# A change to a kernel

A Trainium2 kernel in raw Bass. Each change is traced through the code before it is run; then its result is given, and at the end why.

## The inputs

From the reference program:

~~~python
D_MODEL = 1024
BATCH = 1
SEQ = 512
DEPTH = 1
N_HEADS = 8
HEAD_DIM = 64
V_DIM = 2 * HEAD_DIM
QK_WIDTH = N_HEADS * 2 * HEAD_DIM
ATTN_WIDTH = N_HEADS * V_DIM
Q_BLOCK = 128
SSM_WIDTH = D_MODEL // 2
SSM_GROUP = 16
SSM_GROUPS = SSM_WIDTH // SSM_GROUP
SSM_STATE = 64
DT_MIN = 1e-3
DT_MAX = 1e-1
D_FF = 4 * D_MODEL
N_BUCKETS = 32
MAX_DISTANCE = 128
EPS = 1e-6
IN_WIDTH = 2 * QK_WIDTH + ATTN_WIDTH + SSM_WIDTH + 2 * D_MODEL
SPLITS = [QK_WIDTH, 2 * QK_WIDTH, 2 * QK_WIDTH + ATTN_WIDTH,
          2 * QK_WIDTH + ATTN_WIDTH + SSM_WIDTH,
          2 * QK_WIDTH + ATTN_WIDTH + SSM_WIDTH + D_MODEL]
kernel_name = 'hybrid_diffattn_s5_gated_block'
~~~

The reference program's inputs, by name, type and shape:

~~~text
x: float32 [1, 512, 1024]
g_mix: float32 [1, 1024]
w_in: float32 [1, 1024, 5632]
lambda_q1: float32 [1, 64]
lambda_k1: float32 [1, 64]
lambda_q2: float32 [1, 64]
lambda_k2: float32 [1, 64]
subln_g: float32 [1, 128]
rel_bias: float32 [32, 8]
ssm_a_re: float32 [1, 32, 64]
ssm_a_im: float32 [1, 32, 64]
ssm_log_dt: float32 [1, 32]
ssm_b_re: float32 [1, 32, 64, 16]
ssm_b_im: float32 [1, 32, 64, 16]
ssm_c_re: float32 [1, 32, 16, 64]
ssm_c_im: float32 [1, 32, 16, 64]
ssm_d: float32 [1, 512]
w_glu: float32 [1, 512, 2048]
w_out: float32 [1, 1024, 1024]
g_mlp: float32 [1, 1024]
w1: float32 [1, 1024, 4096]
w2: float32 [1, 4096, 1024]
g_final: float32 [1024]
~~~

## The kernel

This version passes the check below. Parts that the changes do not touch are left out, as marked.

~~~python
import math
from contextlib import ExitStack
import numpy as np
import concourse.bass as bass
from concourse import mybir
from concourse.alu_op_type import AluOpType as ALU
ACT = mybir.ActivationFunctionType
F32 = mybir.dt.float32
F32R = mybir.dt.float32r
P = 128
SEQ, D_MODEL = 512, 1024
N_HEADS, HEAD_DIM, V_DIM = 8, 64, 128
SSM_WIDTH, SSM_GROUP, SSM_GROUPS, SSM_STATE = 512, 16, 32, 64
# ... lines 14 to 18 left out
TOK = SEQ // P
KT = D_MODEL // P
UT = SSM_WIDTH // P
PAIRS = SSM_GROUPS // 2
CHUNK = 8
CHUNKS = SEQ // CHUNK
# ... lines 25 to 28 left out
RING = 4
U_SSM, U_V, U_GA, U_QK, U_GS, U_GLU, U_OUT, U_MLP = 0, 4, 12, 20, 36, 44, 52, 60
U_BT, U_TAPS, U_DRIVE = 10, 13, 15
CHUNKS_FF, UPS, TILES = 4, 8, 4
# ... lines 33 to 40 left out
B_SCORE, B_WT, B_O, B_QK, B_Y, B_S, B_T = 0, 2, 3, 4, 7, 4, 4
# ... lines 42 to 49 left out
def build(nc, x, g_mix, w_in, lambda_q1, lambda_k1, lambda_q2, lambda_k2, subln_g, rel_bias,
# ... lines 51 to 54 left out
    at = {"next": base}
    def sb(name, shape, dt=F32, offset=None):
        size = 4 * int(np.prod(shape[1:]))
        if offset is None:
            offset = at["next"]
            at["next"] += (size + 31) // 32 * 32
        at[name] = offset
        return nc.alloc_sbuf_tensor_at(name, list(shape), dt, offset=offset)
    def sem(name):
        return ctx.enter_context(nc.semaphore(name))
    ident = sb("ident", [P, P])
    hT_hi = sb("hT_hi", [P, KT, SEQ], F32R)
    hT_lo = sb("hT_lo", [P, KT, SEQ], F32R)
    raw = sb("raw", [P, RING, 1024])
    w_hi = sb("w_hi", [P, RING, 1024], F32R)
    w_lo = sb("w_lo", [P, RING, 1024], F32R)
    mixA = sb("mixA", [P, TOK, D_MODEL])
# ... lines 72 to 77 left out
    S = sb("S", [P, 2, PAIRS, CHUNKS])
# ... lines 79 to 89 left out
    cols = sb("cols", [P, 2 * KT + UT])
# ... lines 91 to 95 left out
    rstd2 = sb("rstd2", [P, TOK])
# ... lines 97 to 102 left out
    osq = sb("osq", [P, V_DIM])
# ... lines 104 to 113 left out
    cols_nat = sb("cols_nat", [2 * KT + UT, P], offset=pt + 23552)
# ... lines 115 to 121 left out
    BL = sb("BL", [P, PAIRS, 2, CHUNK, SSM_GROUP], offset=at["mixA"])
# ... lines 123 to 137 left out
    yg = sb("yg", [P, UT, SEQ], offset=at["CL"])
    mixS = sb("mixS", [P, TOK, D_MODEL], offset=at["V"])
    gT_hi = sb("gT_hi", [P, UT, SEQ], F32R, offset=at["qT"])
    gT_lo = sb("gT_lo", [P, UT, SEQ], F32R, offset=at["bias"])
    zt = sb("zt", [P, 2, SEQ], offset=at["Pm"] + 4096)
    x2 = sb("x2", [P, TOK, D_MODEL], offset=at["BT"])
    raw2 = sb("raw2", [P, RING, 1024], offset=at["u_sb"])
    T1_w = sb("T1_w", [P, 2, 1024], offset=at["UTc"])
    xg = sb("xg", [P, TOK, 512], offset=at["UTc"])
# ... lines 147 to 154 stand in the diff
    whole = sb("whole", [P, 2, SEQ], offset=at["CL"] + 12288)
    junk = sb("junk", [P, 512], offset=at["wT"])
    rows_rstd = sb("rows_rstd", [P, SEQ], offset=at["wT"] + 2048)
    ps = ctx.enter_context(nc.psum_tensor("ps", [P, 8, 512], F32))
    g1_col, g2_col, d_col = cols[:, 0:KT], cols[:, KT:2 * KT], cols[:, 2 * KT:2 * KT + UT]
    u_dram = nc.dram_tensor("u_dram", [SEQ, SSM_WIDTH], F32, kind="Internal").ap()
    y_dram = nc.dram_tensor("y_dram", [SEQ, SSM_WIDTH], F32, kind="Internal").ap()
    taps_dram = nc.dram_tensor("taps_dram", [SSM_WIDTH, TAPS * SSM_GROUP], F32, kind="Internal").ap()
    frow_dram = nc.dram_tensor("frow_dram", [N_HEADS, SKEW, BIAS_W], F32, kind="Internal").ap()
    x_in = [sem(f"x_in{t}") for t in range(TOK)]; cols_in = sem("cols_in"); x_again = sem("x_again")
    out_stored = sem("out_stored")
    raw2_in = [sem(f"raw2_in{i}") for i in range(RING)]
# ... lines 167 to 173 stand in the diff
    w_hi_done = sem("w_hi_done"); w_lo_done = sem("w_lo_done"); unit_used = sem("unit_used")
    ident_set = sem("ident_set"); tiles_set = sem("tiles_set")
    x_squared = sem("x_squared"); x_sq = sem("x_sq"); ms_sum = sem("ms_sum")
    scale_ready = sem("scale_ready"); x_rt = sem("x_rt"); x_rstd = sem("x_rstd"); x_scaled = sem("x_scaled")
    turned = sem("turned"); hT_hi_done = sem("hT_hi_done"); hT_lo_done = sem("hT_lo_done")
    u_ready = sem("u_ready"); u_copied = sem("u_copied")
    nat_ready = sem("nat_ready"); nat_copied = sem("nat_copied"); nat_added = sem("nat_added")
    gates_done = sem("gates_done"); zt_used = sem("zt_used")
    cols_turned = sem("cols_turned"); cols_copied = sem("cols_copied")
    prep = sem("prep"); lam_dots = sem("lam_dots"); args_ready = sem("args_ready")
    prm_ready = sem("prm_ready"); prm_copied = sem("prm_copied"); prep_act = sem("prep_act")
    prm_turned = sem("prm_turned")
    bb_done = sem("bb_done"); bb_spread = sem("bb_spread"); spread_set = sem("spread_set"); c_turned = sem("c_turned"); c_packed = sem("c_packed")
    u_stored = sem("u_stored"); u_loaded = sem("u_loaded"); u_paired = sem("u_paired"); ut_turned = sem("ut_turned"); ut_copied = sem("ut_copied")
    BL_done = sem("BL_done"); bt_turned = sem("bt_turned"); bt_copied = sem("bt_copied"); CL_done = sem("CL_done")
    taps_mm = sem("taps_mm"); taps_set = sem("taps_set"); taps_stored = sem("taps_stored"); toep_in = sem("toep_in")
    drive_mm = sem("drive_mm"); drive_read = sem("drive_read"); states_done = sem("states_done")
    CL_kept = sem("CL_kept"); CL_crossed = sem("CL_crossed"); S_turned = sem("S_turned")
    y_mm = sem("y_mm"); y_copied = sem("y_copied"); y_stored = sem("y_stored"); y_loaded = sem("y_loaded"); y_ordered = sem("y_ordered")
    y_turned = sem("y_turned"); gelu_done = sem("gelu_done")
    gT_hi_done = sem("gT_hi_done"); gT_lo_done = sem("gT_lo_done")
    qk_copied = sem("qk_copied")
    score_ready = sem("score_ready"); score_read = sem("score_read"); nmax_ready = sem("nmax_ready")
    exp_done = sem("exp_done"); att_step = sem("att_step"); wT_ready = sem("wT_ready")
    wT_copied = sem("wT_copied"); pv_done = sem("pv_done"); o_squared = sem("o_squared")
    o_gated = sem("o_gated"); rsub_step = sem("rsub_step"); mixed_done = sem("mixed_done")
    f_relu = sem("f_relu"); f_hi_done = sem("f_hi_done")
    f_sq = sem("f_sq"); f_lo_done = sem("f_lo_done"); out_ready = sem("out_ready"); gained = sem("gained")
    rows_gained = sem("rows_gained"); last_gained = sem("last_gained"); row2_ready = sem("row2_ready"); out_ready_hi = sem("out_ready_hi")
# ... lines 203 to 207 left out
    def unit_source(u):
        if u < U_V:
            return row_unit(w_in, 256 * u, COL_U)
        if u < U_GA:
            return row_unit(w_in, 256 * ((u - U_V) % 4), COL_V + 512 * ((u - U_V) // 4))
# ... lines 213 to 232 left out
    def raw_slot(m):
        return raw[:, m, :] if m < RING else raw2[:, m - RING, :]
    def raw_pair(m):
        return raw[:, 2 * m:2 * m + 2, :] if m < 2 else raw2[:, 2 * m - 4:2 * m - 2, :]
    B11, B12, B22, B21 = (raw_pair(m) for m in range(4))
    def raw_landed(eng, c, m, down):
        if m < RING:
            eng.wait_ge(raw_in[m], 16 * (U_MLP // RING + 2 * c + down + 1))
        else:
            eng.wait_ge(raw2_in[m - RING], 16 * (2 * c + down + 1))
# ... lines 243 to 262 left out
    def last_unit(c):
        if c < 2:
            return U_V + 4 * c + 3
# ... lines 266 to 286 left out
    def wait_rows(eng, c, t):
        if t < TOK - 1:
            eng.wait_ge(nat_ready, (TOK - 1) * c + t + 1)
        else:
            eng.wait_ge(unit_used, last_unit(c) + 1)
    @block.sync
    def _(sp):
        for t in range(TOK):
            sp.dma_start(mixA[:, t, :], x[0, P * t:P * t + P, :]).then_inc(x_in[t], 16)
        def load_raw(u):
            if u >= RING:
                sp.wait_ge(w_lo_done, u - RING + 1)
            dst = raw[:, u % RING, :]
            src = unit_source(u)
            sp.dma_start(dst.rearrange("p (k n) -> p k n", k=src.shape[1]), src).then_inc(raw_in[u % RING], 16)
        def load_bias(h):
            if h >= 2:
                sp.wait_ge(score_read, 2 * TOK * (h - 1))
            else:
                sp.wait_ge(taps_mm, 1)
                sp.wait_ge(frow_done, 16)
            for p0 in range(0, P, SKEW):
                src = bass.AP(frow_dram.tensor, h * SKEW * BIAS_W + P - 1 - p0, [[BIAS_W - 1, SKEW], [1, SEQ]])
                sp.dma_start(bias[p0:p0 + SKEW, h % 2, :], src).then_inc(bias_in[h % 2], 16)
        for u in range(RING):
            load_raw(u)
        for src, dst in ((ssm_log_dt[0].rearrange("(i two) -> i two", two=2), dtt[:, 0, :]),
                         (ssm_a_re[0].rearrange("(i two) s -> i (two s)", two=2), prm[:, 0, :]),
                         (ssm_a_im[0].rearrange("(i two) s -> i (two s)", two=2), prm[:, 1, :])):
            sp.dma_start(dst, src).then_inc(prm_in, 16)
        for src, dst in ((bass.AP(subln_g.tensor, 0, [[0, P], [1, V_DIM]]), gsub[:, :]),
# ... lines 318 to 328 left out
            sp.dma_start(dst, src).then_inc(consts_in, 16)
        def load_u():
            sp.wait_ge(u_stored, 16)
            for g2 in range(2):
                src = bass.AP(u_dram.tensor, 256 * g2, [[CHUNK * SSM_WIDTH, CHUNKS], [SSM_WIDTH, CHUNK], [1, 256]])
                dst = u_nat[64 * g2:64 * g2 + 64, :, :, :].rearrange("p t i h -> p t (i h)")
                sp.dma_start(dst, src).then_inc(u_loaded, 16)
# ... lines 336 to 355 left out
        def move_y():
            sp.wait_ge(y_copied, UT)
            for g2 in range(2):
                dst = bass.AP(y_dram.tensor, 256 * g2, [[CHUNK * SSM_WIDTH, CHUNKS], [SSM_WIDTH, CHUNK], [1, 256]])
                src = y_sb[64 * g2:64 * g2 + 64, :, :, :].rearrange("p t i h -> p t (i h)")
                sp.dma_start(dst, src).then_inc(y_stored, 16)
# ... lines 362 to 364 left out
        for u in range(RING, U_MLP):
            load_raw(u)
            if u == U_V + 5:
# ... lines 368 to 385 left out
            if u == U_OUT:
# ... lines 387 to 389 left out
                sp.dma_start(gfin[:, :], bass.AP(g_final.tensor, 0, [[0, P], [1, D_MODEL]])).then_inc(gfin_in, 16)
        def load_block(m, src):
            landed = raw_in[m] if m < RING else raw2_in[m - RING]
            sp.dma_start(raw_slot(m).rearrange("p (k n) -> p k n", k=src.shape[1]), src).then_inc(landed, 16)
        for c in range(CHUNKS_FF):
            for n in range(UPS):
                if c == 0 and n < RING:
                    sp.wait_ge(w_lo_done, U_MLP + n - RING + 1)
                elif c == 0:
                    sp.wait_ge(y_turned, UT)
                else:
                    sp.wait_ge(t4_sum, 16 * c)
                    sp.wait_ge(w_lo_done, product_unit(c - 1, (2, 4, 5, 6)[n // 2], n % 2) + 1)
                load_block(n, up_source(c, n))
            if c:
                sp.wait_ge(w_lo_done, product_unit(c - 1, 3, 1) + 1)
            for i in range(2):
                sp.dma_start(T1_w[:, i, :].rearrange("p (k n) -> p k n", k=2), down_source(c, i)).then_inc(t1_in, 16)
            for m in range(UPS):
                sp.wait_ge(w_lo_done, up_unit(c, m) + 1)
# ... lines 410 to 421 left out
    def half_cols(t, which):
        h = last_half(t) if which else 1 - last_half(t)
        return slice(512 * h, 512 * h + 512)
    def gain_rows(eng, mult, t, done):
        eng.wait_ge(plus_done, PLUS * LAST_FF + 7 + t)
        mult(xg[:, t, :], x2[:, t, half_cols(t, 1)], gfin[:, half_cols(t, 1)], ALU.mult).then_inc(done, 1)
    @block.gpsimd
    def _(pool):
        nc.gpsimd.memset(ident[:, :], 0.0).then_inc(ident_set, 1)
        nc.gpsimd.memset(eps_t[:, :], EPS).then_inc(tiles_set, 1)
        nc.gpsimd.memset(halfpi[:, :], math.pi / 2).then_inc(tiles_set, 1)
        pool.wait_ge(ident_set, 1)
        nc.gpsimd.affine_select(out=ident[:, :], in_=ident[:, :], compare_op=ALU.not_equal, fill=1.0,
# ... lines 435 to 441 stand in the diff
        pool.wait_ge(prm_turned, 1)
        pool.wait_ge(bb_done, 2)
        nc.gpsimd.memset(bbd[:, :, :, :], 0.0).then_inc(spread_set, 1)
        nc.gpsimd.memset(taps[:, :, 0:TAPS * SSM_GROUP - P], 0.0).then_inc(spread_set, 1)
        pool.wait_ge(u_loaded, 32)
        nc.gpsimd.tensor_copy(u_pairs[:, :, :, :], u_nat[:, :, :, :].rearrange("p t i h -> p i t h")).then_inc(u_paired, 1)
        pool.wait_ge(y_loaded, 16)
        for t in range(TOK):
            nc.gpsimd.tensor_copy(y_rows[:, t, :, :, :].rearrange("p i g h -> p g i h"),
                                  y_nat[:, t, :].rearrange("p (g i h) -> p g i h", g=2, i=PAIRS)).then_inc(y_ordered, 1)
        for c in range(CHUNKS_FF):
            pool.wait_ge(t1_in, 32 * (c + 1))
            for i in range(2):
                nc.gpsimd.dma_start(T1_w[:, i, :].rearrange("p (k n) -> p k n", k=2), down_source(c, 2 + i),
                                    accum_op=ALU.add).then_inc(t1_sum, 16)
            for i in range(2):
                raw_landed(pool, c, 2 + i, 1)
                nc.gpsimd.dma_start(raw_slot(2 + i).rearrange("p (k n) -> p k n", k=2), down_source(c, 4 + i),
                                    accum_op=ALU.add).then_inc(t3_sum, 16)
            pool.wait_ge(t3_sum, 32 * (c + 1))
            pool.wait_ge(w_lo_done, product_unit(c, 0, 1) + 1)
            nc.gpsimd.dma_start(B11, B12, accum_op=ALU.add).then_inc(t2_sum, 16)
# ... lines 464 to 466 left out
            pool.wait_ge(w_lo_done, product_unit(c, 1, 1) + 1)
            nc.gpsimd.dma_start(B21, B11, accum_op=ALU.add).then_inc(t4_sum, 16)
        pool.wait_ge(gfin_in, 16)
# ... lines 470 to 475 left out
        for t in range(2):
            pool.wait_ge(p7_joined, t + 1)
            pool.wait_ge(plus_done, PLUS * (LAST_FF - 1) + 9 + t)
            nc.gpsimd.tensor_tensor(x2[:, 2 + t, 0:512], x2[:, 2 + t, 0:512], whole[:, t, :],
                                    ALU.add).then_inc(c21_joined, 1)
# ... lines 481 to 483 left out
    def _(act):
# ... lines 485 to 487 left out
        nc.scalar.activation(osq[:, 0:1], eps_t[:, :], ACT.Sqrt)
        for src, dst in ((col(g_mix[0]), cols_nat[0:KT, :]), (col(g_mlp[0]), cols_nat[KT:2 * KT, :]),
                         (col(ssm_d[0]), cols_nat[2 * KT:, :])):
            act.dma_start(dst, src).then_inc(cols_in, 16)
        for t in range(TOK):
            act.wait_ge(x_in[t], 16)
            nc.scalar.activation(V[:, t, :], mixA[:, t, :], ACT.Square,
# ... lines 495 to 499 left out
        nc.scalar.activation(cols[:, :], ps[:, turn_bank(0, KT - 1), 0:2 * KT + UT],
                             ACT.Identity).then_inc(cols_copied, 1)
        def split_hi(u):
            if u >= N_UNITS:
                return
            act.wait_ge(raw_in[u % RING], 16 * (u // RING + 1))
            if u >= RING:
                act.wait_ge(unit_used, u - RING + 1)
            nc.scalar.activation(w_hi[:, u % RING, :], raw[:, u % RING, :], ACT.Identity).then_inc(w_hi_done, 1)
        def turn_hi(g, k, gain):
            act.wait_ge(turned, KT * g + k + 1)
            kw = {} if gain is None else {"scale": gain[:, k:k + 1]}
            nc.scalar.activation(hT_hi[:, k, :], ps[:, turn_bank(g, k), :], ACT.Identity, **kw).then_inc(hT_hi_done, 1)
        split_hi(0)
        act.wait_ge(cols_copied, 1)
        for k in range(KT):
            turn_hi(0, k, g1_col)
            if k == 2:
                split_hi(1)
        for u in range(U_SSM, U_V):
            split_hi(u + 2)
            if u == 0:
                act.wait_ge(prm_in, 16 * N_PRM)
# ... lines 523 to 532 left out
        for t in range(TOK):
            if t < TOK - 1:
                act.wait_ge(u_ready, t + 1)
            else:
                act.wait_ge(unit_used, U_V)
            nc.scalar.activation(u_sb[:, t, :].rearrange("p (g i h) -> p i g h", g=2, i=PAIRS),
                                 ps[:, B_S + t, :].rearrange("p (i g h) -> p i g h", g=2, i=PAIRS),
# ... lines 540 to 542 left out
        def copy_c():
            for ri in range(2):
                act.wait_ge(c_turned, ri + 1)
                for g2 in range(2):
                    rows = slice(64 * g2, 64 * g2 + 64)
# ... lines 548 to 554 left out
        def keep_cl():
            act.wait_ge(CL_done, 2)
            for g2 in range(2):
                rows = slice(64 * g2, 64 * g2 + 64)
                nc.scalar.activation(CLx[rows, g2, :, :], CL[rows, g2, :, 1:CHUNK + 1, :].rearrange("p i t h -> p i (t h)"),
                                     ACT.Identity).then_inc(CL_kept, 1)
        def copy_bt(ri):
            for n in range(UT):
                act.wait_ge(bt_turned, UT * ri + n + 1)
                nc.scalar.activation(BT[:, 4 * n:4 * n + 4, ri, :],
                                     ps[:, B_S + n, :].rearrange("p (i s) -> p i s", i=4),
                                     ACT.Identity).then_inc(bt_copied, 1)
        for u in range(U_V, U_QK):
            split_hi(u + 2)
            c, last = (u - U_V) // 4, (u - U_V) % 4 == 3
            if u == U_V + 2:
# ... lines 571 to 573 left out
            if u == U_V + 4:
# ... lines 575 to 581 left out
            if last:
                for t in range(TOK):
# ... lines 584 to 587 left out
                    else:
                        if c == 2:
                            act.wait_ge(bt_turned, 2 * UT)
                        nc.scalar.activation(mixA[:, t, 512 * (c - 2):512 * (c - 1)], ps[:, t, :], ACT.Tanh,
                                             scale=0.5).then_inc(nat_copied, 1)
        def copy_qk(v):
# ... lines 594 to 600 left out
            dst = (qT, kT)[v % 2][:, h % 2, :]
            nc.scalar.activation(dst, ps[:, qk_bank(v), :], ACT.Identity,
# ... lines 603 to 621 left out
        def square_o(h):
            act.wait_ge(pv_done, TOK * (h + 1))
            for i in range(TOK):
# ... lines 625 to 627 left out
                nc.scalar.activation(osq[:, :], ps[:, B_O, P * i:P * i + P], ACT.Square,
# ... lines 629 to 714 left out
        def step_hi(g, src):
            act.wait_ge(unit_used, U_MLP + g - RING + 1)
            nc.scalar.activation(w_hi[:, g % RING, :], src, ACT.Identity).then_inc(w_hi_done, 1)
# ... lines 718 to 750 left out
        act.wait_ge(rstd_spread, 1)
# ... lines 752 to 764 left out
        for c in range(CHUNKS_FF):
            for n in range(UPS):
# ... lines 767 to 771 left out
                if c == 0 and n == 1:
                    continue
# ... lines 774 to 778 left out
            for j in range(PRODUCTS):
                if j == 0:
# ... lines 781 to 785 left out
                    continue
# ... lines 787 to 815 left out
    def _(dve):
# ... lines 817 to 822 left out
        TT, TS, STT = nc.vector.tensor_tensor, nc.vector.tensor_scalar, nc.vector.scalar_tensor_tensor
        def turn_lo(g, k, gain):
            dve.wait_ge(hT_hi_done, KT * g + k + 1)
            src, hi = ps[:, turn_bank(g, k), :], hT_hi[:, k, :].bitcast(F32)
            if gain is None:
                ins = TT(hT_lo[:, k, :], src, hi, ALU.subtract)
            else:
                ins = STT(out=hT_lo[:, k, :], in0=src, scalar=gain[:, k:k + 1], in1=hi,
                          op0=ALU.mult, op1=ALU.subtract)
            ins.then_inc(hT_lo_done, 1)
        for t in range(TOK):
            dve.wait_ge(x_rt, t + 1)
# ... lines 835 to 842 stand in the diff
        lo_next = [U_V]
        def split_lo(n=1):
            for _ in range(n):
                u = lo_next[0]
                lo_next[0] += 1
                if u == U_V:
                    dve.wait_ge(w_lo_done, U_V)
                dve.wait_ge(w_hi_done, u + 1)
                TT(w_lo[:, u % RING, :], raw[:, u % RING, :], w_hi[:, u % RING, :].bitcast(F32),
                   ALU.subtract).then_inc(w_lo_done, 1)
# ... lines 853 to 862 left out
        dve.wait_ge(consts_in, 16 * N_CONST)
# ... lines 864 to 866 left out
        for j in range(2):
            nc.vector.tensor_reduce(nlam[:, j:j + 1], lamv[:, j, 0, :], mybir.AxisListType.X,
                                    ALU.add).then_inc(lam_dots, 1)
        link(TS(gsub[:, :], gsub[:, :], (1.0 - LAM_INIT) * 0.5, None, ALU.mult))
# ... lines 871 to 874 left out
        link(TS(prow(TURNS), prow(TH), 1.0 / (2 * math.pi), BIG, ALU.mult, ALU.add))
        settle()
        link(TS(prow(TURNS), prow(TURNS), -BIG, None, ALU.add))
        settle()
        link(STT(out=prow(RED), in0=prow(TURNS), scalar=-C1, in1=prow(TH), op0=ALU.mult, op1=ALU.add))
        settle()
        link(STT(out=prow(RED), in0=prow(TURNS), scalar=-C2, in1=prow(RED), op0=ALU.mult, op1=ALU.add))
        settle()
        link(STT(out=prow(RED), in0=prow(TURNS), scalar=-C3, in1=prow(RED), op0=ALU.mult, op1=ALU.add))
        settle()
        TS(prow(RED), prow(RED), 3.1415925, -3.1415925, ALU.min, ALU.max).then_inc(args_ready, 1)
        dve.wait_ge(args_ready, 2)
        STT(out=prow(ABS), in0=prow(RED), scalar=-1.0, in1=prow(RED), op0=ALU.mult,
# ... lines 888 to 892 left out
        link(TT(prow(DEN), prow(T0), prow(T1), ALU.add))
# ... lines 894 to 899 left out
        link(TS(prow(LR), prow(LR), -1.0, None, ALU.add))
# ... lines 901 to 904 left out
        link(TT(prow(CR), prow(T0), prow(T1), ALU.add))
# ... lines 906 to 909 left out
        link(TT(prow(CI), prow(T0), prow(T1), ALU.subtract))
# ... lines 911 to 920 left out
        TS(frow[:, 0:512], ps[0:N_HEADS, 5, :], 1.0, None, ALU.mult).then_inc(frow_out, 1)
        TS(frow[:, 512:BIAS_W], ps[0:N_HEADS, 6, 0:BIAS_W - 512], 0.0, MASKED, ALU.mult, ALU.add).then_inc(frow_out, 1)
        link(TT(nlam[:, 0:1], nlam[:, 3:4], nlam[:, 2:3], ALU.subtract))
        settle()
        link(TS(nlam[:, 0:1], nlam[:, 0:1], -LAM_INIT, None, ALU.add))
# ... lines 926 to 934 left out
        TT(Bb[:, 0, :, :], bt[:, 0, :, :], bt[:, 1, :, :], ALU.subtract).then_inc(bb_done, 1)
        TT(Bb[:, 1, :, :], bt[:, 2, :, :], bt[:, 3, :, :], ALU.add).then_inc(bb_done, 1)
        def times(out_re, out_im, a_re, a_im, b_re, b_im, n):
# ... lines 938 to 943 left out
            link(TT(out_re, t[0], t[1], ALU.subtract))
            link(TT(out_im, t[2], t[3], ALU.add))
# ... lines 946 to 958 left out
        dve.wait_ge(turned, KT)
# ... lines 960 to 968 left out
        TT(BL[:, :, 0, :, :], BL[:, :, 0, :, :], bl_t[:, 0, :, :, :], ALU.subtract).then_inc(BL_done, 1)
# ... lines 970 to 973 left out
        TT(BL[:, :, 1, :, :], BL[:, :, 1, :, :], bl_t[:, 1, :, :, :], ALU.add).then_inc(BL_done, 1)
        dve.wait_ge(spread_set, 2)
        for ri in range(2):
            for g2 in range(2):
                rows, cols = slice(64 * g2, 64 * g2 + 64), slice(16 * g2, 16 * g2 + 16)
                TS(bbd[rows, ri, :, cols], Bb[rows, ri, :, :], 1.0, None, ALU.mult).then_inc(bb_spread, 1)
# ... lines 980 to 991 left out
        link(TT(CL[:, 0, :, :, :], CL[:, 0, :, :, :], cl_t[:, :, :, :], ALU.subtract))
# ... lines 993 to 997 left out
        STT(out=CL[:, 1, :, :, :], in0=CL[:, 1, :, :, :], scalar=-1.0, in1=cl_t[:, :, :, :],
            op0=ALU.mult, op1=ALU.subtract).then_inc(CL_done, 2)
        split_lo()
        link(TT(mag8[:, 0, :], M_MAG, M_MAG, ALU.mult))
        link(nc.vector.tensor_reduce(eye16[:, :], ident[:, :].rearrange("p (j h) -> p h j", h=SSM_GROUP),
                                     mybir.AxisListType.X, ALU.add))
        s_re, s_im = M_COS, M_SIN
        for lv in range(3):
            link(TT(pwt[:, 0, 0, :], s_re, s_re, ALU.mult))
            link(TT(pwt[:, 1, 0, :], s_im, s_im, ALU.mult))
            link(STT(out=pw[:, lv % 2, 1, :], in0=s_re, scalar=2.0, in1=s_im, op0=ALU.mult, op1=ALU.mult))
            settle()
            link(TT(pw[:, lv % 2, 0, :], pwt[:, 0, 0, :], pwt[:, 1, 0, :], ALU.subtract))
# ... lines 1011 to 1022 left out
        for lv in range(levels):
# ... lines 1024 to 1033 left out
            link(STT(out=q_im, in0=p_re, scalar=2.0, in1=p_im, op0=ALU.mult, op1=ALU.mult))
            settle()
            link(TT(E_re[:, :, n:2 * n], a, b, ALU.subtract))
            link(TT(q_re, pwt[:, 0, 0, :], pwt[:, 1, 0, :], ALU.subtract))
# ... lines 1038 to 1041 left out
            link(TT(E_im[:, :, n:2 * n], a, b, ALU.add))
# ... lines 1043 to 1047 left out
        TS(taps[:, :, own:], ps[:, B_S, :].rearrange("p (b n) -> p b n", b=UT), 1.0, None, ALU.mult).then_inc(taps_set, UT)
        dve.wait_ge(taps_set, UT)
        for b in range(UT):
            at0 = taps[:, b, own:own + SSM_GROUP]
            STT(out=at0, in0=eye16[:, :], scalar=d_col[:, b:b + 1], in1=at0, op0=ALU.mult,
                op1=ALU.add).then_inc(taps_set, 1)
        split_lo()
        dve.wait_ge(drive_mm, 2)
        flat = "p i c -> p (i c)"
        er, ei = E_re[:, :, :].rearrange(flat), E_im[:, :, :].rearrange(flat)
        in_re = ps[:, B_S:B_S + 2, :].rearrange("p b n -> p (b n)")
        in_im = ps[:, B_S + 2:B_S + 4, :].rearrange("p b n -> p (b n)")
# ... lines 1060 to 1083 left out
        TT(S[:, 0, :, 1:], chunks(t[0]), chunks(t[2]), ALU.subtract).then_inc(states_done, 1)
        settle()
        TT(S[:, 1, :, 1:], chunks(t[1]), chunks(t[3]), ALU.add).then_inc(states_done, 1)
        def gate_a(c):
            for t in range(TOK):
                dve.wait_ge(nat_copied, TOK * (2 + c) + t + 1)
                g = mixA[:, t, 512 * c:512 * c + 512].rearrange("p (h v) -> p h v", v=V_DIM)
                STT(out=g, in0=g, scalar=1.0, in1=gsub[:, :].unsqueeze(1).to_broadcast([P, 4, V_DIM]),
                    op0=ALU.add, op1=ALU.mult).then_inc(gates_done, 1)
# ... lines 1093 to 1096 left out
        def pre(n):
# ... lines 1098 to 1103 left out
            for m in range(2):
                nc.vector.tensor_tensor_reduce(
                    out=Pm[:, n % 2, m, 0:L], in0=ps[:, score_bank(n, m), 0:L],
                    in1=bias[:, h % 2, SEQ - L:SEQ], scale=1.0, scalar=-3e38,
                    op0=ALU.add, op1=ALU.max, accum_out=mx[:, n % 2, m:m + 1]).then_inc(score_read, 1)
            dve.wait_ge(score_read, 2 * n + 2)
            TS(nmx[:, n % 2, :], mx[:, n % 2, :], -1.0, None, ALU.mult).then_inc(nmax_ready, 1)
        def post(n):
# ... lines 1112 to 1115 left out
            STT(out=cfac[:, n % 2, :], in0=rinv[:, n % 8, 1:2], scalar=sums[:, n % 2, 0:1], in1=nlam[:, 0:1],
                op0=ALU.mult, op1=ALU.mult).then_inc(att_step, 1)
            dve.wait_ge(att_step, 3 * n + 2)
            STT(out=Pm[:, n % 2, 0, 0:L], in0=Pm[:, n % 2, 1, 0:L], scalar=cfac[:, n % 2, :],
                in1=Pm[:, n % 2, 0, 0:L], op0=ALU.mult, op1=ALU.add).then_inc(att_step, 1)
        def gate_o(h):
            dve.wait_ge(o_squared, TOK * (h + 1))
            for i in range(TOK):
                n = TOK * h + i
                g = mixA[:, i, V_DIM * h:V_DIM * h + V_DIM]
                STT(out=g, in0=ps[:, B_O, P * i:P * i + P], scalar=rinv[:, n % 8, 0:1], in1=g,
# ... lines 1127 to 1143 left out
        def gate_s(c):
            for t in range(TOK):
                dve.wait_ge(nat_copied, TOK * (4 + c) + t + 1)
                g = mixS[:, t, 512 * c:512 * c + 512]
                TS(g, g, 0.25, 0.25, ALU.mult, ALU.add).then_inc(gates_done, 1)
        gate_s(0)
        split_lo_to(U_GS + 7)
        for k in range(UT):
            dve.wait_ge(gT_hi_done, k + 1)
            TT(gT_lo[:, k, :], yg[:, k, :], gT_hi[:, k, :].bitcast(F32), ALU.subtract).then_inc(gT_lo_done, 1)
        split_lo_to(U_GLU + 2)
        gate_s(1)
        for half in range(2):
            cols = slice(512 * half, 512 * half + 512)
            split_lo_to(U_GLU + 4 * half + 3)
            for t in range(TOK):
# ... lines 1160 to 1162 left out
                STT(out=mixS[:, t, cols], in0=zt[:, n % 2, :], scalar=1.0, in1=mixS[:, t, cols],
                    op0=ALU.add, op1=ALU.mult).then_inc(zt_used, 1)
# ... lines 1165 to 1167 left out
            if half:
                for k in range(0, 4):
                    turn_lo(1, k, None)
# ... lines 1171 to 1179 left out
            for t in range(TOK):
                dve.wait_ge(nat_added, TOK * half + t + 1)
                for h in range(4 * half, 4 * half + 4):
                    hc = slice(V_DIM * h, V_DIM * h + V_DIM)
                    STT(out=mixA[:, t, hc], in0=mixA[:, t, hc], scalar=rsub[:, t, h:h + 1], in1=mixS[:, t, hc],
                        op0=ALU.mult, op1=ALU.add).then_inc(mixed_done, 1)
                if t == 1:
                    split_lo()
        for k in range(4, 8):
            turn_lo(1, k, None)
        dve.wait_ge(x_again, 16 * TOK)
        def add_chunk(c, index):
            for t in range(TOK):
                wait_rows(dve, c, t)
                cols = slice(512 * (c % 2), 512 * (c % 2) + 512)
                TT(x2[:, t, cols], x2[:, t, cols], ps[:, t, :], ALU.add).then_inc(nat_added, 1)
# ... lines 1196 to 1198 left out
        for k in range(0, 4):
            turn_lo(2, k, g2_col)
        split_lo_to(U_OUT + 10)
        add_chunk(11, 3)
        for k in range(4, 8):
            turn_lo(2, k, g2_col)
        def step_lo(g, src):
            dve.wait_ge(w_hi_done, U_MLP + g + 1)
            TT(w_lo[:, g % RING, :], src, w_hi[:, g % RING, :].bitcast(F32), ALU.subtract).then_inc(w_lo_done, 1)
# ... lines 1208 to 1212 left out
        def relu_f(c, n):
            dve.wait_ge(unit_used, up_unit(c, n) + 1)
            dve.wait_ge(f_sq, max(0, UPS * c + n - 1))
            STT(out=fr[:, n % 2, :], in0=ps[:, up_bank(c, n), :], scalar=0.0, in1=rows_rstd[:, :],
                op0=ALU.max, op1=ALU.mult).then_inc(f_relu, 1)
        def f_lo(c, n):
            q, b = n // 2, (n // 2) % 2
            if n % 2 == 0:
                op, src = slice(A11, A11 + 1), fs[:, b, 0:1, 0:256]
            else:
                op, src = slice(A12, A22 + 1), fs[:, b, 1, :].rearrange("p (a t) -> p a t", a=2)
            dve.wait_ge(f_hi_done, 3 * (TILES * c + q) + n % 2 + 1)
            TT(fa_lo[:, op, q, :], src, fa_hi[:, op, q, :].bitcast(F32), ALU.subtract).then_inc(f_lo_done, 1)
        def sums_f(c, q):
            b, done = q % 2, 4 * (TILES * c + q)
# ... lines 1228 to 1231 left out
            TT(s1, a22, a21, ALU.subtract).then_inc(f_sum, 1)
            TT(s3, a11, a21, ALU.subtract).then_inc(f_sum, 1)
            dve.wait_ge(f_sum, done + 1)
            STT(out=s2, in0=s1, scalar=-1.0, in1=a11, op0=ALU.mult, op1=ALU.subtract).then_inc(f_sum, 1)
            dve.wait_ge(f_sum, done + 3)
            TT(s4, a12, s2, ALU.add).then_inc(f_sum, 1)
        def sums_lo(c, q):
            dve.wait_ge(f_hi_done, 3 * (TILES * c + q) + 3)
            TT(fa_lo[:, S1:S4 + 1, q, :], fsum[:, :, :], fa_hi[:, S1:S4 + 1, q, :].bitcast(F32),
               ALU.subtract).then_inc(f_lo_done, 1)
        def plus(c, j, t, row, side, before):
            product_done(dve, c, j, t)
            dve.wait_ge(plus_done, max(0, before))
            cols = slice(512 * side, 512 * side + 512)
            TT(x2[:, row, cols], x2[:, row, cols], ps[:, product_bank(c, j, t), :],
               ALU.subtract if j == 3 else ALU.add).then_inc(plus_done, 1)
# ... lines 1248 to 1264 left out
        def join_p1():
            for t in range(2):
                product_done(dve, LAST_FF, 0, t)
                dve.wait_ge(plus_done, PLUS * LAST_FF + 1 + t)
                TT(x2[:, t, 0:512], x2[:, t, 0:512], ps[:, t, :], ALU.add).then_inc(p1_joined, 1)
        def join_p6():
            for t in range(2):
                product_done(dve, LAST_FF, 2, t)
                dve.wait_ge(whole_set, t + 1)
                TT(whole[:, t, :], whole[:, t, :], ps[:, 2 + t, :], ALU.add).then_inc(p6_joined, 1)
            for t in range(2):
                dve.wait_ge(p6_joined, t + 1)
                dve.wait_ge(plus_done, PLUS * (LAST_FF - 1) + 7 + t)
                TT(x2[:, t, 512:1024], x2[:, t, 512:1024], whole[:, t, :], ALU.subtract).then_inc(c12_joined, 1)
        def join_p7():
            for t in range(2):
                product_done(dve, LAST_FF, 4, t)
                dve.wait_ge(c12_joined, t + 1)
                TT(whole[:, t, :], whole[:, t, :], ps[:, 4 + t, :], ALU.add).then_inc(p7_joined, 1)
            for t in range(2):
                dve.wait_ge(p7_joined, t + 1)
                dve.wait_ge(plus_done, PLUS * (LAST_FF - 1) + 4 + 2 * t)
                TT(x2[:, 2 + t, 512:1024], x2[:, 2 + t, 512:1024], whole[:, t, :], ALU.subtract).then_inc(c22_joined, 1)
        def row_rstd(t):
            dve.wait_ge(x_rt, TOK + 2 + t + 1)
            nc.vector.reciprocal(rstd[:, 2, t:t + 1], ms[:, 2, 1, t:t + 1]).then_inc(x_rstd, 1)
            dve.wait_ge(x_rstd, TOK + t + 1)
        def finish_row(t):
            row_rstd(t)
            cols = half_cols(t, 1)
            STT(out=x2[:, t, cols], in0=x2[:, t, cols], scalar=rstd[:, 2, t:t + 1], in1=gfin[:, cols],
                op0=ALU.mult, op1=ALU.mult).then_inc(out_ready_hi, 1)
        up_lo(0, 2)
        dve.wait_ge(x_sq, 2 * TOK + 1)
# ... lines 1299 to 1310 stand in the diff
        for c in range(CHUNKS_FF):
            for n in range(UPS):
                early = c == 0 and n < 2
                if n == 0 and c:
                    plus_p4(c - 1, 1)
                if n and not early and not (c == 0 and n == 2):
                    relu_f(c, n - 1)
                if n + 2 < UPS:
                    if not early:
# ... lines 1320 to 1366 left out
        dve.wait_ge(gfin_in, 16)
# ... lines 1368 to 1375 left out
        TS(x2[:, 2, half_cols(2, 1)], xg[:, 2, :], rstd[:, 2, 2:3], None, ALU.mult).then_inc(out_ready_hi, 1)
        dve.wait_ge(gained, 3)
        TS(x2[:, 2, half_cols(2, 0)], x2[:, 2, half_cols(2, 0)], rstd[:, 2, 2:3], None, ALU.mult).then_inc(row2_ready, 1)
        row_rstd(3)
        dve.wait_ge(last_gained, 1)
        TS(x2[:, 3, half_cols(3, 1)], xg[:, 3, :], rstd[:, 2, 3:4], None, ALU.mult).then_inc(out_ready_hi, 1)
    @block.tensor
    def _(pe):
        def mm3(dst, a_hi, a_lo, b_hi, b_lo, start, stop):
            nc.tensor.matmul(dst, a_hi, b_hi, start=start, stop=False)
            nc.tensor.matmul(dst, a_hi, b_lo, start=False, stop=False)
            return nc.tensor.matmul(dst, a_lo, b_hi, start=False, stop=stop)
        def col_mm(u, bank, ks):
            for k in ks:
                c = slice(P * k, P * k + P)
                mm = mm3(ps[:, bank, :], w_hi[:, u % RING, c], w_lo[:, u % RING, c],
                         hT_hi[:, k, :], hT_lo[:, k, :], k == 0, k == KT - 1)
            return mm
        def row_unit_mm(u, c, r, n_rows, hi, lo, ready, per_row, tiles=range(TOK)):
            if 0 in tiles:
                pe.wait_ge(w_lo_done, u + 1)
            for t in tiles:
                if r == 0:
                    nat_free(c, t)
                for k2 in range(2):
# ... lines 1401 to 1403 left out
                    wc = slice(512 * k2, 512 * k2 + 512)
                    tc_ = slice(P * t, P * t + P)
                    mm = mm3(ps[:, t, :], hi[:, k, tc_], lo[:, k, tc_], w_hi[:, u % RING, wc],
                             w_lo[:, u % RING, wc], r == 0 and k2 == 0, r == n_rows - 1 and k2 == 1)
# ... lines 1408 to 1415 left out
        def nat_free(c, t):
            if c == 0:
                pe.wait_ge(hT_lo_done, KT)
# ... lines 1419 to 1436 left out
        def turn(g, ks, src, ready, count):
            pe.wait_ge(ready, count)
            for k in ks:
                if k >= 4:
                    pe.wait_ge(hT_lo_done, KT * g + k - 3)
# ... lines 1442 to 1445 left out
                elif g == 2:
                    pe.wait_ge(hT_lo_done, 2 * KT)
                for t in range(TOK):
                    mm = nc.tensor.transpose(ps[:, turn_bank(g, k), P * t:P * t + P], src[:, t, P * k:P * k + P],
                                             ident[:, :])
                mm.then_inc(turned, 1)
        def turn_x(t, k):
            return nc.tensor.transpose(ps[:, turn_bank(0, k), P * t:P * t + P], mixA[:, t, P * k:P * k + P],
                                       ident[:, :])
        pe.wait_ge(ident_set, 2)
        for t in range(TOK):
            pe.wait_ge(x_scaled, t + 1)
            for k in range(KT - 1):
                mm = turn_x(t, k)
                if t == TOK - 1:
                    mm.then_inc(turned, 1)
            if t == 0:
                pe.wait_ge(cols_in, 16 * N_COLS)
                nc.tensor.transpose(ps[:, turn_bank(0, KT - 1), 0:2 * KT + UT], cols_nat[:, :],
                                    ident[0:2 * KT + UT, 0:2 * KT + UT]).then_inc(cols_turned, 1)
        pe.wait_ge(cols_copied, 1)
# ... lines 1467 to 1478 stand in the diff
                    mm = mm3(ps[:, B_S + t, :], hT_hi[:, k, tc_], hT_lo[:, k, tc_], w_hi[:, u, wc], w_lo[:, u, wc],
                             k == 0, k == KT - 1)
                if t == TOK - 1:
                    unit_done(mm)
                elif u == U_V - 1:
                    mm.then_inc(u_ready, 1)
        def turn_prm():
            pe.wait_ge(prm_ready, 1)
            pe.wait_ge(u_copied, 1)
            for n, row in enumerate((4, 5, 6, 15, 16)):
                mm = nc.tensor.transpose(ps[:, 4, PAIRS * n:PAIRS * n + PAIRS], prm[:, row, :],
                                         ident[0:PAIRS, 0:PAIRS])
            mm.then_inc(prm_turned, 1)
        def bias_row():
            pe.wait_ge(consts_in, 16 * N_CONST)
# ... lines 1494 to 1497 left out
        def turn_c():
            for ri in range(2):
# ... lines 1500 to 1503 left out
                for ut in range(UT):
                    mm = nc.tensor.transpose(ps[:, 4 + ri, P * ut:P * ut + P],
                                             c_nat[:, ri, ut, :, :].rearrange("p a s -> p (a s)"), ident[:, :])
                mm.then_inc(c_turned, 1)
        def turn_u():
            pe.wait_ge(u_paired, 1)
            for n in range(UT):
# ... lines 1511 to 1516 left out
                for j in range(4):
                    mm = nc.tensor.transpose(ps[:, ut_bank(n), P * j:P * j + P], u_pairs[:, 4 * n + j, :, :].rearrange("p t h -> p (t h)"),
                                             ident[:, :])
                mm.then_inc(ut_turned, 1)
        def turn_bl(ri):
            pe.wait_ge(BL_done, ri + 1)
            for n in range(UT):
# ... lines 1524 to 1527 left out
                for j in range(4):
                    mm = nc.tensor.transpose(ps[:, B_S + n, P * j:P * j + P],
                                             BL[:, 4 * n + j, ri, :, :].rearrange("p t h -> p (t h)"), ident[:, :])
                mm.then_inc(bt_turned, 1)
        def kernel_taps():
# ... lines 1533 to 1535 left out
            for i in range(PAIRS):
                q, b = i % 4, i // 4
                for ri in range(2):
                    mm = nc.tensor.matmul(ps[32 * q:32 * q + 32, B_S, P * b:P * b + P], bbd[:, ri, i, :],
# ... lines 1540 to 1542 left out
        def drive():
            pe.wait_ge(bt_copied, 2 * UT)
            pe.wait_ge(taps_set, 1)
            for ri in range(2):
                for i in range(PAIRS):
                    for g2 in range(2):
                        half = slice(64 * g2, 64 * g2 + 64)
                        mm = nc.tensor.matmul(ps[half, B_S + 2 * ri + i // 8, 64 * (i % 8):64 * (i % 8) + 64],
# ... lines 1551 to 1553 left out
        def readouts(b):
# ... lines 1555 to 1561 left out
            for i in range(4 * b, 4 * b + 4):
                for g2 in range(2):
                    half = slice(64 * g2, 64 * g2 + 64)
                    nc.tensor.matmul(ps[half, B_Y, P * (i % 4):P * (i % 4) + P], UTc[:, i, half],
                                     toep[:, 2 * i + g2, :], start=True, stop=False, tile_position=(0, 64 * g2))
                for g2 in range(2):
                    half = slice(64 * g2, 64 * g2 + 64)
# ... lines 1569 to 1571 left out
        def turn_y():
            pe.wait_ge(y_ordered, TOK)
            pe.wait_ge(y_copied, UT)
            for k in range(UT):
# ... lines 1576 to 1579 left out
                for t in range(TOK):
                    rows = y_rows[:, t, 4 * k:4 * k + 4, :, :].rearrange("p i g h -> p (i g h)")
                    mm = nc.tensor.transpose(ps[:, turn_y_bank(k), P * t:P * t + P], rows, ident[:, :])
                mm.then_inc(y_turned, 1)
        for u in range(U_V, U_QK):
            row_unit_mm(u, (u - U_V) // 4, (u - U_V) % 4, 4, hT_hi, hT_lo, None, 0)
            if u == U_V:
                turn_prm()
                bias_row()
            if u == U_V + 1:
                turn_c()
            if u == U_V + 3:
# ... lines 1592 to 1600 left out
        def qk_part(v, ks):
            u = U_QK + v
            if ks[0] == 0:
                pe.wait_ge(w_lo_done, u + 1)
# ... lines 1605 to 1611 left out
            if ks[-1] == KT - 1:
                unit_done(mm)
        for v in range(2):
            qk_part(v, range(KT))
        def scores(n):
# ... lines 1617 to 1623 left out
            for m in range(2):
                rows = slice(HEAD_DIM * m, HEAD_DIM * m + HEAD_DIM)
# ... lines 1626 to 1628 left out
        def turn_w(n):
# ... lines 1630 to 1632 left out
            for j in range(n % TOK + 1):
                mm = nc.tensor.transpose(ps[:, B_WT, P * j:P * j + P], Pm[:, n % 2, 0, P * j:P * j + P],
                                         ident[:, :])
# ... lines 1636 to 1645 left out
        def gate_tile(t):
            nat_free(4, t)
            for r in range(4):
                u = U_GS + r
                pe.wait_ge(w_lo_done, u + 1)
                for k2 in range(2):
                    k = 2 * r + k2
                    tc_, wc = slice(P * t, P * t + P), slice(512 * k2, 512 * k2 + 512)
                    mm = mm3(ps[:, gate_bank(4, t), :], hT_hi[:, k, tc_], hT_lo[:, k, tc_], w_hi[:, u % RING, wc],
                             w_lo[:, u % RING, wc], k == 0, k == KT - 1)
# ... lines 1656 to 1679 left out
        for j in range(2):
            row_unit_mm(U_GS + 4, 5, 0, 4, hT_hi, hT_lo, None, 0, range(j, j + 1))
            pv(BLOCKS - 2 + j)
        turn_y()
        for u in range(U_GS + 4, U_GLU):
            row_unit_mm(u, 5, u - U_GS - 4, 4, hT_hi, hT_lo, None, 0, range(2, TOK) if u == U_GS + 4 else range(TOK))
        for u in range(U_GLU, U_OUT):
            n = u - U_GLU
            row_unit_mm(u, 6 + n // 2, n % 2, 2, gT_hi, gT_lo, gT_lo_done, 0)
            if n == 5:
                turn(1, range(0, 4), mixA, mixed_done, 16)
        for u in range(U_OUT, U_MLP):
            n = u - U_OUT
            if n == 1:
                row_unit_mm(u, 10, 1, 4, hT_hi, hT_lo, hT_lo_done, KT, range(0, 2))
                turn(1, range(4, 8), mixA, mixed_done, 32)
                row_unit_mm(u, 10, 1, 4, hT_hi, hT_lo, hT_lo_done, KT, range(2, TOK))
            else:
                row_unit_mm(u, 10 + n // 4, n % 4, 4, hT_hi, hT_lo, hT_lo_done, KT)
# ... lines 1699 to 1708 stand in the diff
            if c == 0 and n < 4:
                pe.wait_ge(hT_lo_done, 2 * KT + (3, 4, 5, 6)[n])
            elif c == 0:
                pe.wait_ge(f_relu, (0, 0, 0, 0, 1, 2, 5, 6)[n])
            elif n < 2:
                pe.wait_ge(plus_done, PLUS * (c - 1) + 9 + n)
            else:
                pe.wait_ge(f_relu, UPS * c + n - 1)
            for k in range(KT):
                if c == 0 and n == 0:
                    if k == 4:
                        turn(2, range(4, 8), x2, nat_added, 4 * TOK)
                    pe.wait_ge(hT_lo_done, 2 * KT + k + 1)
                w = slice(P * k, P * k + P)
                mm = mm3(ps[:, bank, :], w_hi[:, u % RING, w], w_lo[:, u % RING, w], hT_hi[:, k, :], hT_lo[:, k, :],
                         k == 0, k == KT - 1)
            unit_done(mm)
        def product(c, j):
# ... lines 1727 to 1729 left out
            for t in range(2):
                bank, rows = product_bank(c, j, t), slice(P * t, P * t + P)
                if c == 0 and j in (0, 2, 4):
# ... lines 1733 to 1736 left out
                    else:
                        pe.wait_ge(hT_lo_done, 2 * KT + t + 1)
# ... lines 1739 to 1751 left out
                for i in range(2):
                    u = product_unit(c, j, i)
                    if t == 0:
                        pe.wait_ge(w_lo_done, u + 1)
                    for k2 in range(2):
                        q, w = 2 * i + k2, slice(512 * k2, 512 * k2 + 512)
# ... lines 1758 to 1761 left out
                        mm = mm3(ps[:, bank, :], fa_hi[:, op, q, rows], fa_lo[:, op, q, rows],
                                 w_hi[:, u % RING, w], w_lo[:, u % RING, w], begins, ends and q == TILES - 1)
# ... lines 1764 to 1793 left out
~~~

## The check

Each version is built for the chip and then run in the instruction-level simulator with its race detector on. The run must end, and the outputs must be finite and agree with the reference within bounds. A version can fail by a data race, a semaphore race, a deadlock, NaN or inf, wrong values, a read of memory that it has not written, or a refusal by the build. The simulator fills memory that was never written with NaN and refuses most reads of bytes that still belong to an earlier tile.

## Change 1, to the kernel above

~~~diff
--- before.py
+++ after.py
@@ -147,8 +147,9 @@
     fa_hi = sb("fa_hi", [P, 7, TILES, 256], F32R, offset=at["mixA"])
     fa_lo = sb("fa_lo", [P, 7, TILES, 256], F32R, offset=at["S"])
     fr = sb("fr", [P, 2, SEQ], offset=at["mixA"] + 28672)
-    diag = sb("diag", [P, TOK, P], offset=at["mixA"] + 28672)
-    ones = sb("ones", [P, P], offset=at["mixA"] + 28672 + 2048)
+    diag_hi = sb("diag_hi", [P, TOK, P], F32R, offset=at["mixA"] + 28672)
+    diag_lo = sb("diag_lo", [P, TOK, P], F32R, offset=at["mixA"] + 28672 + 2048)
+    ones = sb("ones", [P, P], F32R, offset=at["osq"])
     fs = sb("fs", [P, 2, 2, SEQ], offset=at["CL"])
     gfin = sb("gfin", [P, D_MODEL], offset=at["CL"] + 8192)
     fsum = sb("fsum", [P, 4, 256], offset=at["CL"] + 12288)
@@ -167,7 +168,7 @@
     diag_set = sem("diag_set"); rstd_spread = sem("rstd_spread"); rows_rstd_set = sem("rows_rstd_set")
     f_sum = sem("f_sum"); t1_in = sem("t1_in"); t1_sum = sem("t1_sum"); t2_sum = sem("t2_sum"); t3_sum = sem("t3_sum"); t4_sum = sem("t4_sum"); plus_done = sem("plus_done"); whole_set = sem("whole_set"); p1_joined = sem("p1_joined"); p6_joined = sem("p6_joined")
     c12_joined = sem("c12_joined"); p7_joined = sem("p7_joined"); c22_joined = sem("c22_joined"); c21_joined = sem("c21_joined")
-    consts_in = sem("consts_in"); prm_in = sem("prm_in"); gfin_in = sem("gfin_in")
+    consts_in = sem("consts_in"); w0_part = sem("w0_part"); prm_in = sem("prm_in"); gfin_in = sem("gfin_in")
     frow_out = sem("frow_out"); frow_done = sem("frow_done"); frow_mm = sem("frow_mm")
     bias_in = [sem(f"bias_in{i}") for i in range(2)]
     raw_in = [sem(f"raw_in{i}") for i in range(RING)]
@@ -435,7 +436,8 @@
                                 base=0, pattern=[[-1, P]], channel_multiplier=1).then_inc(ident_set, 1)
         nc.gpsimd.memset(powers[:, 0, 0, :], 1.0).then_inc(tiles_set, 1)
         nc.gpsimd.memset(powers[:, 0, 1, :], 0.0).then_inc(tiles_set, 1)
-        for u in range(U_V):
+        pool.wait_ge(w_lo_done, 1)
+        for u in range(1, U_V):
             pool.wait_ge(w_hi_done, u + 1)
             nc.gpsimd.tensor_tensor(w_lo[:, u % RING, :], raw[:, u % RING, :],
                                     w_hi[:, u % RING, :].bitcast(F32), ALU.subtract).then_inc(w_lo_done, 1)
@@ -835,8 +837,15 @@
             nc.vector.reciprocal(rstd[:, 0, t:t + 1], ms[:, 0, 1, t:t + 1]).then_inc(x_rstd, 1)
             dve.wait_ge(x_rstd, t + 1)
             TS(mixA[:, t, :], mixA[:, t, :], rstd[:, 0, t:t + 1], None, ALU.mult).then_inc(x_scaled, 1)
+        def first_lo(k, done):
+            wc = slice(512 * k, 512 * k + 512)
+            TT(w_lo[:, 0, wc], raw[:, 0, wc], w_hi[:, 0, wc].bitcast(F32), ALU.subtract).then_inc(done, 1)
+        dve.wait_ge(w_hi_done, 1)
+        first_lo(0, w0_part)
         dve.wait_ge(cols_copied, 1)
-        for k in range(KT):
+        turn_lo(0, 0, g1_col)
+        first_lo(1, w_lo_done)
+        for k in range(1, KT):
             turn_lo(0, k, g1_col)
         def prow(i):
             return prm[:, i, :]
@@ -1299,12 +1308,16 @@
         TT(ms[:, 1, 1, :], ms[:, 1, 0, :], ms[:, 1, 1, :], ALU.add).then_inc(ms_sum, 1)
         dve.wait_ge(mixed_done, 32)
         dve.wait_ge(turned, 2 * KT)
-        nc.vector.memset(ones[:, :], 1.0).then_inc(diag_set, 1)
+        TS(ones[:, :], ident[:, :], 0.0, 1.0, ALU.mult, ALU.add).then_inc(diag_set, 1)
         dve.wait_ge(x_rt, TOK + 1)
         nc.vector.reciprocal(rstd2[:, :], ms[:, 1, 1, :]).then_inc(scale_ready, 1)
         dve.wait_ge(scale_ready, 1)
         for t in range(TOK):
-            TS(diag[:, t, :], ident[:, :], rstd2[:, t:t + 1], None, ALU.mult).then_inc(diag_set, 1)
+            TS(diag_hi[:, t, :], ident[:, :], rstd2[:, t:t + 1], None, ALU.mult).then_inc(diag_set, 1)
+        for t in range(TOK):
+            dve.wait_ge(diag_set, 2 + t)
+            STT(out=diag_lo[:, t, :], in0=ident[:, :], scalar=rstd2[:, t:t + 1], in1=diag_hi[:, t, :].bitcast(F32),
+                op0=ALU.mult, op1=ALU.subtract).then_inc(diag_set, 1)
         up_lo(0, 3)
         dve.wait_ge(rstd_spread, 1)
         dve.wait_ge(rows_rstd_set, 1)
@@ -1467,12 +1480,28 @@
         for t in range(TOK):
             mm = turn_x(t, KT - 1)
         mm.then_inc(turned, 1)
+        def first_mm3():
+            a, b = slice(0, P), slice(0, 512)
+            dst = ps[:, B_S, :]
+            pe.wait_ge(hT_hi_done, 1)
+            pe.wait_ge(w_hi_done, 1)
+            nc.tensor.matmul(dst, hT_hi[:, 0, a], w_hi[:, 0, b], start=True, stop=False)
+            pe.wait_ge(w0_part, 1)
+            nc.tensor.matmul(dst, hT_hi[:, 0, a], w_lo[:, 0, b], start=False, stop=False)
+            pe.wait_ge(hT_lo_done, 1)
+            nc.tensor.matmul(dst, hT_lo[:, 0, a], w_hi[:, 0, b], start=False, stop=False)
         for u in range(U_SSM, U_V):
-            pe.wait_ge(w_lo_done, u + 1)
+            if u:
+                pe.wait_ge(w_lo_done, u + 1)
             for t in range(TOK):
-                if u == U_SSM:
+                if u == U_SSM and t:
                     pe.wait_ge(hT_lo_done, t + 1)
                 for k in (2 * u, 2 * u + 1):
+                    if u == U_SSM and t == 0:
+                        if k == 0:
+                            first_mm3()
+                            continue
+                        pe.wait_ge(w_lo_done, 1)
                     if t == 0:
                         pe.wait_ge(hT_lo_done, k + 1)
                     tc_, wc = slice(P * t, P * t + P), slice(512 * (k % 2), 512 * (k % 2) + 512)
@@ -1699,10 +1728,11 @@
             if n == 6:
                 turn(2, range(0, 4), x2, nat_added, 3 * TOK)
         def spread_rstd():
-            pe.wait_ge(diag_set, 1 + TOK)
-            for t in range(TOK):
-                mm = nc.tensor.matmul(ps[:, 2, P * t:P * t + P], ones[:, :], diag[:, t, :], start=True, stop=True)
-            mm.then_inc(rstd_spread, 1)
+            pe.wait_ge(diag_set, 1 + 2 * TOK)
+            flat = "p t q -> p (t q)"
+            nc.tensor.matmul(ps[:, 2, :], ones[:, :], diag_hi[:, :, :].rearrange(flat), start=True, stop=False)
+            nc.tensor.matmul(ps[:, 2, :], ones[:, :], diag_lo[:, :, :].rearrange(flat), start=False,
+                             stop=True).then_inc(rstd_spread, 1)
         def up(c, n):
             u, bank = up_unit(c, n), up_bank(c, n)
             pe.wait_ge(w_lo_done, u + 1)
~~~

### Trace

**Step 1. The diff, hunk by hunk.**
- Allocation: `diag`/`ones` become `diag_hi`, `diag_lo` (F32R, mixA+28672 and +30720) and `ones` (F32R, on `osq`).
- Semaphore `w0_part` is added.
- Pool: its `w_lo` loop drops u=0 and waits `w_lo_done` 1 first.
- Vector: `first_lo(0, w0_part)` and `first_lo(1, w_lo_done)` surround `turn_lo(0, 0, g1_col)`.
- Vector: `ones` by TS, four `diag_hi`, four `diag_lo`, all incrementing `diag_set`.
- Tensor: `first_mm3` replaces the mm3 of u=0, t=0, k=0, with its own waits; other waits of unit 0 move.
- Tensor: `spread_rstd` becomes two F32R matmuls into bank 2.

**Step 2. Space and earlier tenants of the diag tiles.** `diag_hi` is 4·128·4 = 2048 bytes and `diag_lo` the same, so they cover mixA+28672..32768. `fa_hi` is 7·4·256·4 = 28672 bytes and ends where they begin. `fr` is 2·512·4 = 4096 bytes on exactly the same range. The old tiles used 2560 bytes of it, so 1536 bytes are new, all within `fr`'s range. Before writing, Vector waits `mixed_done` 32 and `turned` 2·KT, so the mixing and the mixA turns are over. The tenant after mixA's 16384 bytes is declared in left-out lines. On the other side, Vector waits `rstd_spread` 1 before going on to the `relu_f` calls, which write `fr`, so the two matmuls have finished reading.

**Step 3. `ones` on `osq`.** Both are 512 bytes. The printed writers of `osq` are the early Sqrt on column 0 and the squares in `square_o`. Vector's `gate_o` waits `o_squared` TOK·(h+1) for each head, which puts the last square behind it. Further uses of `osq` in the left-out Scalar lines cannot be seen. `TS(ones, ident, 0.0, 1.0, mult, add)` gives 1.0 from a finite `ident`.

**Step 4. `diag_set` counts.** `ones` makes 1, the hi tiles 2, 3, 4, 5, the lo tiles 6 to 9. `diag_lo` at t=0 waits 2, at t=3 waits 5; each is the increment of its own hi tile. `rstd2` is covered by `scale_ready`. PE waits 1+2·4 = 9, the exact total. All increments come from Vector, whose queue the Trainium skill (PSUM page) calls strict FIFO. The counts agree.

**Step 5. The spread matmuls.** The output is [128, 512] fp32, one bank. The first has start=True over all columns, the second adds. Each column sums one diagonal entry of hi plus one of lo, which restores `rstd2` to split precision. Values and shapes are sound.

**Step 6. Who makes `w_lo` of unit 0, and can anything starve?** Vector waits `w_hi_done` 1; Scalar reaches `split_hi(0)` right after the `cols` copy, with nothing needed from Vector beyond the scaled rows. `first_lo(1)` follows `turn_lo(0,0)`, which needs `hT_hi_done` 1, from `turned` 1 and `cols_copied`. Pool then passes `w_lo_done` 1 and makes 2, 3, 4. Vector's `split_lo` waits 4 before its first. Neither engine's increments can be mistaken for the other's. No cycle appears.

**Step 7. Does the reload of raw slot 0 overtake the first half's read?** SP loads unit 4 into slot 0 after `w_lo_done` 1, the increment of `first_lo(1)`. `first_lo(0)` signals only `w0_part`, but is earlier on Vector's FIFO queue and both read the same slot in turn. The later completion covers it. For reads by PE, k=0 has `w0_part` 1 and k=1 has `w_lo_done` 1, which match the halves 0:512 and 512:1024.

**Step 8. The destination of `first_mm3`.** `dst = ps[:, B_S, :]` is bank 4. Before the first matmul stand only `pe.wait_ge(hT_hi_done, 1)` and `pe.wait_ge(w_hi_done, 1)`. `pe.wait_ge(hT_lo_done, 1)` stands before the third. Question: does anyone still read bank 4 then? `turn_lo(0, 0, ...)` reads `ps[:, turn_bank(0, 0), :]`, and the definition of `turn_bank` is left out, so the mapping must come from the printed code.

The group-0 transposes write k=0..6 for all four t with no wait for any bank to be freed, and the `cols` transpose goes to the bank of k=7 while the other seven still hold data. All seven are then read after t=3. So the eight k need eight distinct banks, and one of them holds bank 4.

In the version before, the first matmul into bank 4 (u=0, t=0, k=0) came after `hT_lo_done` 1 exactly: t+1 = 1 and k+1 = 1. Vector frees the banks in order k=0, 1, 2, ... If bank 4 belonged to any k above 0, that earlier version would write it before `turn_lo(0, k)` had read it, a race. It passes, so `turn_bank(0, 0)` is bank 4. The waits t+1 for t=2 and 3, beyond the 2 that the operands need, fit banks 6 and 7 being k=2 and k=3.

**Step 9. Order of the two accesses in the new version.** Scalar finishes `turn_hi(0,0)` and raises `hT_hi_done` to 1. That one value releases both Vector's `turn_lo(0,0)`, which reads all 512 columns of bank 4, and PE's first matmul, which overwrites all 512 columns of bank 4 with start=True. `w_hi_done` 1 is reached earlier, at `split_hi(0)`. PE's next wait, `w0_part`, comes after that matmul and is signalled before `turn_lo(0,0)`, so it orders nothing here. `hT_lo_done` 1 comes only ahead of the third matmul. Nothing orders the read with the first or second matmul. It is also a same-bank collision in the sense of the Trainium skill's PSUM page: TensorE write against VectorE read in the same quadrants. Should the write come first, `hT_lo` for k=0 would additionally be computed from product data.

**Step 10. The rest of unit 0.** For t=0, k=1 the waits are `w_lo_done` 1 and `hT_lo_done` 2. For t=1, 2, 3 the kept wait t+1 frees banks 5, 6, 7. The start flag in `first_mm3` is set once, and k=1 accumulates; the three products match mm3. Only bank 4 lost its guard.

**Step 11. Weighing.** The unordered PE write and Vector read of bank 4 are met in the opening phase, on every schedule lacking an order between them. Everything later, including the diag split, closes or rests on unseen lines. The race detector should report a data race on PSUM bank 4, ahead of any wrong value.

Verdict before the run: it fails with a data race (chance of passing: 4 in 100).

### Result

The version failed with a data race.

~~~text
PsumBankConflict: PSUM bank conflict (core 0): PE WRITE(ps) and the earlier DVE READ(ps) both use PSUM bank 4, partitions 0-31, and nothing orders them: the earlier instruction is DVE instruction #10 and engine PE is only synchronized with DVE instructions through #8.
Prior Instruction I-1896 : DVE TensorScalarPtr wait:S[hT_hi_done]>=1 out=[dt.float32r@hT_lo_51_set:[[4096, 128], [1, 512]]] in=[dt.float32@ps_set+2048:[[4096, 128], [1, 512]], dt.float32@cols_74_set:[[20, 128], [1, 1]], dt.float32@hT_hi_50_set:[[4096, 128], [1, 512]]] op0=AluOpType.mult reverse0=False op1=AluOpType.subtract reverse1=False apply_transpose=False is_tensor_scalar_addr=False is_scalar_tensor_tensor=True is_tensor_tensor_scan=False negate_second_output=False  update:S[hT_lo_done]++1
Current Instruction I-3679 :  PE Matmult wait:S[w_hi_done]>=1 out=[dt.float32@ps_set+2048:[[4096, 128], [1, 512]]] in=[dt.float32r@w_hi_53_set:[[4096, 128], [1, 512]], dt.float32r@hT_hi_50_set:[[4096, 128], [1, 128]]] start_tensor_calc=True stop_tensor_calc=False tile_size=(128, 128) tile_position=(0, 0) 
~~~

## Trying a fix

Step 9 found it. DVE #10 is `turn_lo(0, 0, g1_col)`, reading bank 4; the PE write is the first matmul of `first_mm3`. PE knows DVE through #8, the last `x_scaled`. The wait for `hT_lo_done` 1 must precede that matmul.

~~~diff
--- before.py
+++ after.py
@@ -1486,8 +1486,8 @@
             pe.wait_ge(hT_hi_done, 1)
             pe.wait_ge(w_hi_done, 1)
+            pe.wait_ge(hT_lo_done, 1)
             nc.tensor.matmul(dst, hT_hi[:, 0, a], w_hi[:, 0, b], start=True, stop=False)
             pe.wait_ge(w0_part, 1)
             nc.tensor.matmul(dst, hT_hi[:, 0, a], w_lo[:, 0, b], start=False, stop=False)
-            pe.wait_ge(hT_lo_done, 1)
             nc.tensor.matmul(dst, hT_lo[:, 0, a], w_hi[:, 0, b], start=False, stop=False)
         for u in range(U_SSM, U_V):
~~~

PE now starts unit 0 only after `turn_lo(0, 0, g1_col)` has read bank 4, as before the change, yet still ahead of `first_lo(1, w_lo_done)`. That Vector read needs nothing from these matmuls, so no cycle arises, and no count or address moves. The remaining risk is a later fault that the race hid: `ones` on `osq`, or the 1536 new bytes of `diag_lo`, against left-out lines. The printed waits make that unlikely. Chance of passing: 87 in 100.

The patched version passed the check.

The pass confirms that the moved wait cures the fault, in the simulator's check; the patched version was not run on a chip. It gives up the overlap of the first two products with the read by `turn_lo(0, 0, g1_col)`. The forecast puts PE's start "ahead of" `first_lo(1, w_lo_done)`, but no wait orders the two; they may overlap, and they touch different halves of `w_lo`. The `w0_part` wait is now implied by `hT_lo_done` 1, since Vector runs `first_lo(0, w0_part)` first.

## Why change 1 failed

The rule is the message's, and the Trainium skill's PSUM page agrees: TensorE and VectorE may not be in one bank and quadrant at once, and the hardware does not arbitrate. Before the change, `pe.wait_ge(hT_lo_done, t + 1)` protected the bank ahead of the first matmul.

On a chip, harm comes wherever the two meet: a collision error and wrong reads. If the matmul went first, `hT_lo` would be built from product data.

The trace in hindsight. The forecast of a data race on bank 4 was right. Step 9 decided it, with step 8 supplying the bank.

Step 8 worked around the left-out `turn_bank` by inference from the older waits; the message confirms bank 4 for k=0. Its further reading, banks 6 and 7 for k=2 and k=3, stays an inference that the message does not show.

Step 3 left later uses of `osq` open, and step 2 the tenant after mixA. The patched version keeps the diag and `ones` changes and passes, so the check found no fault in those placements, although the left-out lines still do not show why.

To carry over. When a first matmul is moved ahead of a wait because its operands are ready earlier, check whether that wait also marked another engine's last read or write of the destination PSUM bank. An operand's own semaphore does not by itself show that the other engine has finished with the bank.
